# A change to a kernel

A Trainium2 kernel in raw Bass. Each change is traced through the code before it is run; then its result is given, and at the end why.

## The inputs

From the reference program:

~~~python
D_MODEL = 1024
BATCH = 1
SEQ = 512
DEPTH = 2
N_MIXERS = 2
N_CONV = (DEPTH + 1) // 2
N_ATTN = DEPTH // 2
CONV_WIDTH = 31
N_HEADS = 8
HEAD_DIM = D_MODEL // (2 * N_HEADS)
V_DIM = 2 * HEAD_DIM
Q_BLOCK = 128
NUM_BUCKETS = 32
MAX_EXACT = NUM_BUCKETS // 2
MAX_DISTANCE = 128
D_FF = int(math.ceil(8 * D_MODEL / 3 / 256) * 256)
PLE_DIM = 256
EPS = 1e-6
CHUNK = 64
A_HEADS = 8
A_HEAD_DIM = 64
A_WIDTH = A_HEADS * A_HEAD_DIM
IDX_HEADS = 8
IDX_DIM = 64
TOPK_MAX = 256
B_WIDTH = 512
B_GROUPS = 8
SHORT_CONV = 3
C_WIDTH = 512
POOL_WINDOWS = (2, 4, 8, 16)
C_GROUPS = len(POOL_WINDOWS)
C_GROUP_DIM = C_WIDTH // C_GROUPS
D_HEADS = 8
D_NOPE = 64
D_ROPE = 32
D_V = 64
Q_LORA = 384
KV_LORA = 256
ROPE_BASE = 10000.0
D_FF_2 = 2816
FFN_CONV = 3
LN_EPS = 1e-5
RMS_EPS = 1e-6
DN_ALPHA = (2 * DEPTH) ** 0.25
DN_BETA = (8 * DEPTH) ** -0.25
NEG = -1e30
EVEN_IN = sum(EVEN_SIZES)
EVEN_OUT = A_WIDTH + B_WIDTH
ODD_SIZES = (C_WIDTH, Q_LORA, KV_LORA, D_ROPE)
N_ODD = DEPTH // 2
def setup_inputs(seed=0):
    out = dict(first_inputs(seed))
    for name, value in second_inputs(seed + 1).items():
        if name != "x":
            out[name + "_2"] = value
    return out
def setup_inputs(seed=0):
    import zlib
    import numpy as np
    out = dict(_drawn_inputs(seed))
    spreads = {}
    factors = {'attn_lambda_k2': 2.992,
     'ple_norm_g': 3.713,
     'ada_b_2': 3.18,
     'ln_mix_g_2': 3.728,
     'ln_mix_b_2': 3.979,
     'ln_ffn_g_2': 3.982,
     'ln_ffn_b_2': 4.013,
     'q_norm_g_2': 8.0,
     'w_uq_2': 4.317,
     'kv_norm_g_2': 8.0}
    for name, (base, spread) in spreads.items():
        noise = np.random.default_rng([zlib.crc32(name.encode()), seed]).standard_normal(out[name].shape)
        drawn = base * np.exp(spread * noise) if base else spread * noise
        out[name] = __import__('jax').numpy.asarray(drawn.astype(out[name].dtype))
    for name, factor in factors.items():
        out[name] = (out[name] * factor).astype(out[name].dtype)
    return out
~~~

## The kernel

This version passes the check below. Parts that the changes do not touch are left out, as marked.

~~~python
import math
from contextlib import ExitStack
import concourse.bass as bass
import numpy as np
from concourse import mybir
F32 = mybir.dt.float32
F32R = mybir.dt.float32r
ALU = mybir.AluOpType
ACT = mybir.ActivationFunctionType
AX = mybir.AxisListType
P = 128
S = 512
D = 1024
DC = D // P
# ... lines 15 to 17 left out
HC = FC // 2
CONV = 31
PE_TAPS = (6, 6, 6, 6, 6, 6, 6, 18)
SIDE_TAPS = (7, 7, 7, 7, 7, 7, 7, 5)
PLE = 256
HEADS = 8
LAMBDA_INIT = 0.8 - 0.6 * math.exp(-0.3)
BUCKETS = 32
DN_ALPHA = 4 ** 0.25
EPS_RMS, EPS_LN = 1e-6, 1e-5
NEG = -1e30
# ... lines 29 to 31 left out
QK_DIM = NOPE + ROPE
# ... lines 33 to 45 left out
PARAM_AT, _n = {}, 0
for _name, _w in PARAM_WIDTHS:
    PARAM_AT[_name] = _n
    _n += _w
N_PARAMS = _n
# ... lines 51 to 56 left out
N_CONSTS = _n
# ... lines 58 to 117 left out
class Step:
    def __init__(self, first, counter=None, unroll=0):
        self.first, self.counter, self.unroll = first, counter, unroll
    def at(self, f):
        if self.counter is None:
            return f(self.first)
        return f(self.first) + self.counter * (f(self.first + self.unroll) - f(self.first))
def run_steps(engine, n, body, unroll=4, peel=0, tail=0):
# ... lines 126 to 139 left out
    def next(self, sem, n=1):
        self.seen[sem.name] = self.seen.get(sem.name, 0) + n
        return self.seen[sem.name]
    def take(self, sem, n):
        return self.next(sem, n) - n
class Chain:
    def __init__(self, engine, sem):
        self.engine, self.sem = engine, sem
        self.base = self.local = 0
        self.per, self.step_base = 0, 0
    def begin(self, per):
        self.base += self.local
        self.local, self.per = 0, per
# ... lines 153 to 160 left out
    def __call__(self, instruction, open_=0):
# ... lines 162 to 164 left out
def build(nc, a, out):
    stages, landed_due, tiles_after, split_no, slot_width, hi_free = plan_slots()
    n_slots = len(slot_width)
    with ExitStack() as ctx:
# ... lines 169 to 175 left out
        def sem(name):
            return ctx.enter_context(nc.semaphore(name))
# ... lines 178 to 181 left out
        u_hi, u_lo = sb("u_hi", DC * S, F32R), sb("u_lo", DC * S, F32R)
# ... lines 183 to 186 left out
        par = sb("par", N_PARAMS)
        con = sb("con", N_CONSTS)
# ... lines 189 to 193 left out
        ps = ctx.enter_context(nc.psum_tensor("ps", [P, 8, S], F32))
        bias_rows = nc.dram_tensor("bias_rows", [HEADS, 640], F32).ap()
        def chunk(t, c, n=1):
            return t[:, c * S:(c + n) * S]
        def pcol(name, i=0):
            at = PARAM_AT[name] + i
            return par[:, at:at + 1]
# ... lines 201 to 211 left out
        ident, flip, ones, ones64 = const("ident"), const("flip"), const("ones"), const("ones64")
        key_fold, chunkmask, ahead = const("key_fold"), const("chunkmask"), const("ahead")
        eps_rms, eps_ln = con[:, CONST_AT["eps"]:CONST_AT["eps"] + 1], con[:, CONST_AT["eps"] + 1:CONST_AT["eps"] + 2]
        sq = [chunk(tmp, 0), chunk(tmp, 1)]
        sum1, sum2 = chunk(tmp, 2), chunk(tmp, 3)
        rinv = [chunk(tmp, 4), chunk(tmp, 5)]
# ... lines 218 to 224 left out
        v_sb = arena[:, 0:4096]
# ... lines 226 to 254 left out
        early_taps, late_taps = sum(PE_TAPS[:5]), sum(PE_TAPS[5:])
        diag_early, diag_late = arena[:, DC * S:DC * S + early_taps * P], act[:, diag_at:diag_at + late_taps * P]
        pe_base = [sum(PE_TAPS[:c]) for c in range(DC)]
        side_base = [sum(SIDE_TAPS[:c]) for c in range(DC)]
        side_adds = [sum(SIDE_TAPS[:c]) - c for c in range(DC + 1)]
        def tap_diag(c, t):
            at = pe_base[c] + t
            src, at = (diag_early, at) if c < 5 else (diag_late, at - early_taps)
            return src[:, at * P:(at + 1) * P]
        def tap_columns(c0, c1):
            at = PARAM_AT["conv_dw_w"]
            return [par[:, at + c * CONV:at + c * CONV + PE_TAPS[c]] for c in range(c0, c1)]
# ... lines 267 to 270 left out
        def even_k(g):
            return [rinv[0], rinv[1], sum1, sum2][g // 2] if g % 2 else chunk(act, E_K + g // 2)
# ... lines 273 to 275 left out
        index_raw = rinv[0]
# ... lines 277 to 281 left out
        rowsum = small[:, 40:48]
        rowinv = small[:, 48:56]
        lam = small[:, 56:64]
        cond = small[:, 0:8]
        qkv_root, value_root = sum2, small[:, 8:12]
# ... lines 287 to 293 stand in the diff
        bias_stored = sem("bias_stored")
        out_stored = sem("out_stored")
        tile_done = sem("tile_done")
        tile_used = sem("tile_used")
        h_ready = sem("h_ready")
        squared = sem("squared")
        summed = sem("summed")
        stat_done = sem("stat_done")
# ... lines 302 to 314 left out
        rinv_done = sem("rinv_done")
        t_ready = sem("t_ready")
        hi_done = sem("hi_done")
        x_ready = sem("x_ready")
# ... lines 319 to 326 left out
        diag_early_built, diag_late_built = sem("diag_early_built"), sem("diag_late_built")
# ... lines 328 to 337 left out
        cond_ready = sem("cond_ready")
        gate_scaled = sem("gate_scaled")
        d_chain, a_chain = sem("d_chain"), sem("a_chain")
        qk_normed = sem("qk_normed")
        ln_done = sem("ln_done")
        bias_in = sem("bias_in")
        bias_mm = sem("bias_mm")
        bias_sb = sem("bias_sb")
        lam_in = sem("lam_in")
        lam_mm = sem("lam_mm")
        lam_exp = sem("lam_exp")
# ... lines 349 to 370 left out
            "diff": dict(heads=HEADS, comps=2, norm=True),
            "dsa": dict(heads=HEADS, comps=1, norm=False),
            "mla": dict(heads=HEADS, comps=1, norm=False),
        }
        block = ctx.enter_context(nc.Block())
# ... lines 376 to 387 stand in the diff
                    s = (k0 + st.first) % RING
                    if k0 + st.first >= RING:
                        sp.wait_ge(tile_done, st.at(lambda j: tiles_after[k0 + j - RING]))
                    for dst, src in sources(st, raw[s]):
                        sp.dma_start(dst, src).then_inc(landed[s], 16)
                if only is not None:
                    body(Step(only))
                    return
                run_steps(sp, slots, body, unroll, peel=4)
            def columns(w, st, f, width=256):
                w = w.rearrange("(c p) n -> p c n", p=P)
                if st.counter is None:
# ... lines 400 to 405 left out
            def pair(wa, wb, at_a=0, at_b=0, kb=DC):
                def f(st, slot):
                    return [
                        (k_by(slot[:, 0:DC * P], DC, P), columns(wa, st, lambda j: at_a + j * P, P)),
                        (k_by(slot[:, DC * P:], kb, P), columns(wb, st, lambda j: at_b + j * P, P)),
                    ]
                return f
            def ffn(i, gate, up, dn, at_b=0):
                for z, part in enumerate("ab"):
# ... lines 415 to 421 stand in the diff
            sp.dma_start(p_sb[:, 0:2 * S].rearrange("p (c n) -> p c n", c=2), a["p_t"][0].rearrange("(c p) n -> p c n", p=P)).then_inc(p_landed, 16)
            ffn(0, a["ffn_w_gate"][0], a["ffn_w_up"][0], a["ffn_w_down"][0])
            load("ple0", pair(a["ple_w_gate"][0], a["ple_w_proj"][0], kb=2))
            w = a["attn_w_qkv"]
            def load_unit(u):
                name = QKV_UNITS[u]
                j = int(name[-1])
                load(name, pair(w, w, j * P, D + j * P) if name.startswith("qk") else plain(w, 2 * D + j * 256))
            def load_bias(hd):
                if hd >= 2:
                    sp.wait_ge(max_done, 2 * NB * (hd - 1))
                sp.dma_start(bias_tab[hd % 2], bass.AP(bias_rows.tensor, hd * 640, [[1, P], [1, S]])).then_inc(bias_landed[hd % 2], 16)
            for u in range(4):
                load_unit(u)
            sp.wait_ge(bias_stored, 16)
            sp.wait_ge(mod_ready, n.next(mod_ready))
# ... lines 438 to 448 left out
            sp.wait_ge(tile_done, stages["wo"][2] + 1)
            sp.dma_start(p_sb[:, 0:2 * S].rearrange("p (c n) -> p c n", c=2), a["p_t"][1].rearrange("(c p) n -> p c n", p=P)).then_inc(p_landed, 16)
            ffn(1, a["ffn_w_gate"][1], a["ffn_w_up"][1], a["ffn_w_down"][1])
            load("ple1", pair(a["ple_w_gate"][1], a["ple_w_proj"][1], kb=2))
            def load_rows(heads):
                for g in heads:
                    r = distance_rows(g)
                    sp.dma_start(even_q(g)[r], a["position"][r, 0:S]).then_inc(rows_landed, 16)
                    sp.dma_start(even_k(g)[r], a["position"][r, (1 + g) * S:(2 + g) * S]).then_inc(rows_landed, 16)
# ... lines 458 to 460 left out
            def key_and_w(st, slot):
                to = slot[:, 0:DC * 136].rearrange("p (c n) -> p c n", c=DC)
# ... lines 463 to 466 left out
            sp.wait_ge(mod_ready, n.next(mod_ready))
            sp.dma_start(slopes, a["late"][:, 0:HEADS * P]).then_inc(tables_landed, 16)
            load("e_qk", plain(w, 0))
            sp.wait_ge(scores_ready, 8 * HEADS + 3 * HEADS)
# ... lines 471 to 473 left out
            load("e_gate", plain(w, 2120))
            load("e_out", plain(a["ev_w_out"]))
            sp.wait_ge(tile_done, stages["e_out"][2] + 1)
            sp.dma_start(rope_tab, a["late"][:, HEADS * P:]).then_inc(tables_landed, 16)
            ffn(2, a["ffn_w_up2"][0], a["ffn_w_up2"][0], a["ffn_w_down2"][0], at_b=FF)
            load("o_in", plain(a["od_w_in"]))
            load("o_uq", plain(a["w_uq"], 0, 3))
            load("o_ukv", lambda st, slot: [(k_by(slot, 2, D), a["w_ukv"].rearrange("(c p) n -> p c n", p=P))])
            load("o_pool", lambda st, slot: [(k_by(slot, 4, P), a["pool_w"].rearrange("g c d -> c g d"))])
            load("o_out", plain(a["od_w_out"]))
            ffn(3, a["ffn_w_up2"][1], a["ffn_w_up2"][1], a["ffn_w_down2"][1], at_b=FF)
            for c in range(DC):
                sp.wait_ge(h_out, c + 1)
                sp.dma_start(out[c * P:(c + 1) * P], chunk(h, c)).then_inc(out_stored, 16)
            sp.wait_ge(out_stored, 16 * DC)
        @block.tensor
# ... lines 490 to 496 stand in the diff
                pe.wait_ge(w_ready, st.at(lambda j: split_no[k0 + j]))
                return w_hi[k % HI_RING], w_lo[k % RING]
            def raw_slot(name, j=0):
                k = stages[name][0] + j
# ... lines 501 to 559 left out
            def stage_down(name):
                t0 = stages[name][2]
                x0 = n.take(x_ready, HC)
# ... lines 563 to 572 left out
            def rms_stat(adds=9):
                n.take(squared, DC)
                pe.wait_ge(summed, n.next(summed, adds))
                pe.matmul(ps[:, 4], ones, sum2, start=True, stop=True).then_inc(stat_done, 1)
# ... lines 577 to 670 left out
            def qkv_attention():
                G = HEADS
                first = stages["qk0"][2]
                x0 = n.take(x_ready, DC)
                l0, s0, q0 = n.take(ln_done, G), n.take(scaled, 4 * G), n.take(squared, G)
# ... lines 676 to 789 left out
                pe.wait_ge(ln_done, l0 + G)
                for j in range(1, 4):
                    w = slot_of("wo", Step(j))
                    for i in range(2):
                        bank = open_tile(first_wo, Step(j), 2, i)
# ... lines 795 to 806 stand in the diff
                    pe.wait_ge(diag_early_built if c == 0 else diag_late_built, 5 if c == 0 else 3)
                if c >= 2:
                    pe.wait_ge(pe_taps_used, c - 1)
                for t in range(PE_TAPS[c]):
                    mm = pe.matmul(ps[:, 4 + c % 2], tap_diag(c, t), conv_in[c % 3][:, t:t + S], start=t == 0, stop=t == PE_TAPS[c] - 1)
                mm.then_inc(pe_taps_done, 1)
            stage_gemm("pw1", behind=lambda c: pe_taps(c - 1) if c else None)
            pe_taps(DC - 1)
            ln_stat(chunk(conv_out, DC - 1), lambda: pe.wait_ge(h_ready, DC), adds=16)
            stage_gemm("pw2")
            for i in range(2):
                for part in "ab":
                    stage_gemm(f"up{i}{part}", wait=part == "a", stat=rms_stat if part == "a" else None)
                    stage_down(f"down{i}{part}")
                pe.wait_ge(p_ready, i + 1)
                stage_gemm(f"ple{i}", (xu, lambda k: (chunk(p_hi, k), chunk(p_lo, k))), kc=(DC, 2), stat=rms_stat)
# ... lines 823 to 920 left out
        def _(dve):
# ... lines 922 to 930 left out
            def sums_begin(ln):
                dve.memset(sum2, 0.0).then_inc(summed, 1)
                if ln:
                    dve.memset(sum1, 0.0).then_inc(summed, 1)
                return n.take(summed, 16 if ln else 9), n.take(squared, DC)
            def sums_add(st, base, src, ln):
                s0, q0 = base
                if ln:
                    dve.wait_ge(summed, st.at(lambda j: s0 + 2 + 2 * j))
                    dve.tensor_tensor(sum1, sum1, src, ALU.add).then_inc(summed, 1)
                dve.wait_ge(squared, st.at(lambda j: q0 + j + 1))
                if not ln:
                    dve.wait_ge(summed, st.at(lambda j: s0 + 1 + j))
                dve.tensor_tensor(sum2, sum2, sq[st.first % 2], ALU.add).then_inc(summed, 1)
            def low(t, hi, lo, count):
                dve.wait_ge(hi_done, count)
                dve.tensor_tensor(lo, t, hi.bitcast(F32), ALU.subtract).then_inc(x_ready, 1)
# ... lines 948 to 964 stand in the diff
                n.take(x_ready, 0 if last else DC)
                def centre(c):
                    link(dve.scalar_tensor_tensor(chunk(src, c), ps[:, 4], -1.0 / D, chunk(src, c), ALU.mult, ALU.add))
                def operand_low(c):
                    dve.wait_ge(hi_done, i0 + c + 1)
                    dve.tensor_tensor(chunk(u_lo, c), full, chunk(u_hi, c).bitcast(F32), ALU.subtract).then_inc(x_ready, 1)
# ... lines 971 to 974 left out
                link(dve.scalar_tensor_tensor(var, ps[:, 5], 1.0 / D, rinv[1], ALU.mult, ALU.subtract))
# ... lines 976 to 979 left out
                dve.wait_ge(rinv_done, n.next(rinv_done))
                for c in range(DC):
                    dve.tensor_tensor(chunk(src, c), chunk(src, c), root, ALU.mult).then_inc(xn_ready, 1)
# ... lines 983 to 997 left out
            def residual(name, bias=None, gate=None, first=True, sums=True, scaled=False, gain=None, between=None):
                t0 = stages[name][2]
                ln = gate is not None
                base = sums_begin(False) if sums and not ln else None
                if ln and sums:
                    q0 = n.take(squared, DC)
# ... lines 1004 to 1051 left out
                if gain:
                    for c in range(DC):
                        body(Step(c))
                    i0, _ = n.take(hi_done, DC), n.take(x_ready, DC)
# ... lines 1056 to 1094 left out
            def up_stage(i, part):
                t0 = stages[f"up{i}{part}"][2]
                a0, y0, i0, x0 = [n.take(s_, HC) for s_ in (act_done, t_ready, hi_done, x_ready)]
# ... lines 1098 to 1120 left out
            def up_conv_stage(i, layer, part):
                t0 = stages[f"up{i}{part}"][2]
                a0, i0, x0 = n.take(act_done, 3 * HC), n.take(hi_done, HC), n.take(x_ready, HC)
# ... lines 1124 to 1145 left out
            def ple_stage(i, sums):
# ... lines 1147 to 1149 left out
                if sums:
                    base = sums_begin(False)
# ... lines 1152 to 1164 left out
                if sums:
                    for j in range(DC):
                        body(Step(j))
                    i0, _ = n.take(hi_done, DC), n.take(x_ready, DC)
# ... lines 1169 to 1186 left out
            def qkv_attention():
# ... lines 1188 to 1190 left out
                i0 = n.take(hi_done, G)
# ... lines 1192 to 1281 left out
            def attention(kind, beside=None):
# ... lines 1283 to 1287 left out
                i0, x0 = [n.take(s_, G if norm else G // 2) for s_ in (hi_done, x_ready)]
# ... lines 1289 to 1305 left out
                for g in range(G + 4 if norm else G + 3):
                    if C == 2 and g == G:
                        mix(G - 1)
                    if g < G:
                        for i in range(4 * C):
# ... lines 1311 to 1317 left out
                            if kind == "dsa":
                                if i == 0 and g >= 2:
                                    dve.wait_ge(turned, t0 + 4 * (g - 1))
                                dve.tensor_tensor_reduce(probs(kind, g, 0, b), bank, masks[:, b * S:b * S + (b + 1) * P], -1.0, 3e38,
                                                         ALU.add, ALU.min, nmax[:, i:i + 1]).then_inc(max_done, 1)
# ... lines 1323 to 1337 left out
                    if norm and 0 <= g - 4 < G:
                        low_u(g - 4, i0 + g - 3, act_tmp[g % 2])
                    if not norm and g % 2 == 0 and g >= 4:
                        low_u(out0 + g // 2 - 2, i0 + g // 2 - 1, act_tmp[g // 2 % 2])
                    if 0 <= g - 2 < G:
                        dve.wait_ge(o_done, o0 + g - 1)
                        if kind == "diff":
                            if g >= 4:
                                dve.wait_ge(x_ready, x0 + g - 3)
                            dve.tensor_copy(act_tmp[g % 2], ps[:, 2]).then_inc(o_copied, 1)
                        elif g % 2 == 1:
                            if g >= 7:
                                dve.wait_ge(x_ready, x0 + (g - 3) // 2 - 1)
                            dve.tensor_copy(act_tmp[(g - 3) // 2 % 2], ps[:, 2]).then_inc(o_copied, 1)
                    if norm and 0 <= g - 3 < G:
# ... lines 1353 to 1380 stand in the diff
            a0 = n.take(act_done, DC)
            base = sums_begin(True)
            link.begin(0)
            def conv_gate(c):
                bank = one_tile(t0 + 2 * c)
# ... lines 1386 to 1389 left out
                link(dve.scalar_tensor_tensor(conv_in[c % 3][:, CONV - 1:], bank, pcol("conv_b_pw1", c),
                                              act_tmp[c % 2], ALU.add, ALU.mult))
                dve.sem_inc(tile_used, 2)
                dve.sem_inc(conv_in_ready, 1)
            def conv_taps(c):
                cin, y = conv_in[c % 3], chunk(conv_out, c)
                taps = range(PE_TAPS[c], CONV - SIDE_TAPS[c])
# ... lines 1397 to 1399 left out
                for k, t in enumerate(taps):
# ... lines 1401 to 1407 left out
                    else:
                        if k == 1:
                            dve.wait_ge(pe_taps_done, c + 1)
                        to = y if k == (len(taps) - 1) // 2 * 2 else acc
# ... lines 1412 to 1455 left out
            i0, _ = n.take(hi_done, DC), n.take(x_ready, DC)
# ... lines 1457 to 1521 left out
            i0, _ = n.take(hi_done, 4), n.take(x_ready, 4)
# ... lines 1523 to 1549 left out
            def pool_means(g):
                win = WINDOWS[g]
                src, k = pool_in[g], 1
                while k < win:
# ... lines 1554 to 1556 left out
                    src, k = dst, 2 * k
# ... lines 1558 to 1597 left out
            i0, _ = n.take(hi_done, 4), n.take(x_ready, 4)
            n.take(t_ready, 4)
            def pooled(g):
                if g == 0:
                    t0 = stages["o_pool"][2]
                    for i in range(4):
                        dve.tensor_scalar(pool_in[i][:, 16:], one_tile(t0 + i), pcol("pool_scale", i), None, ALU.mult).then_inc(t_ready, 1)
                    dve.wait_ge(t_ready, n.seen["t_ready"])
# ... lines 1606 to 1617 left out
        def _(pool):
            inverses = [0]
            def low_halves(name, first, last):
                k0 = stages[name][0]
                def body(st):
                    j = first + st.first
                    at = lambda x: k0 + first + x
                    r, width = (k0 + j) % RING, slot_width[k0 + j]
                    pool.wait_ge(w_rounded, st.at(lambda x: split_no[at(x)]))
                    pool.tensor_tensor(w_lo[r][:, 0:width], raw[r][:, 0:width], w_hi[(k0 + j) % HI_RING][:, 0:width].bitcast(F32),
                                       ALU.subtract).then_inc(w_ready, 1)
                run_steps(pool, last - first, body, 4, tail=1 if name == "o_in" else 0)
# ... lines 1630 to 1636 left out
            def side_sums(c):
                acc = side_acc[c % 2]
                for i in range(1, SIDE_TAPS[c]):
                    m = side_adds[c] + i - 1
                    pool.wait_ge(side_ready, side_base[c] + i + 1)
# ... lines 1642 to 1660 stand in the diff
                    continue
                if name in QKV_UNITS[2:]:
                    continue
                if name == "wo":
                    after = (QKV_UNITS + ("wo", "wo"))[2:]
                    for i in range(HEADS + 1):
                        units = head_units(i)
                        nexts = [after[QKV_UNITS.index(u)] for u in units]
                        if len(units) == 2:
                            low_halves(nexts[0], 0, 1)
                        if i >= 1:
                            normalise("diff", (i - 1,))
                        if nexts[-1] == "wo":
                            low_halves("wo", i - HEADS + 1, i - HEADS + 2)
                        else:
                            low_halves(nexts[-1], 0, 1)
# ... lines 1677 to 1684 left out
        def _(sc):
# ... lines 1686 to 1690 left out
            def squares(wait, src, ln, loop=True):
                s0 = n.take(summed, DC - 1 if ln else 9)
                def body(st):
                    wait(st)
                    if loop or st.first >= 2:
                        sc.wait_ge(summed, st.at(lambda j: s0 + (j - 1 if ln else j)))
                    sc.activation(sq[st.first % 2], chunk_at(src, st, lambda j: j), ACT.Square).then_inc(squared, 1)
                if loop:
                    run_steps(sc, DC, body, 4)
                else:
                    for c in range(DC):
                        body(Step(c))
            def split(k):
                st, f = (Step(0), lambda _: k) if isinstance(k, int) else k
                slot = f(st.first)
                if slot >= n_slots or split_no[slot] == 0:
                    return
                if slot >= HI_RING:
                    sc.wait_ge(tile_done, st.at(lambda j: hi_free[f(j)]))
                sc.wait_ge(landed[slot % RING], st.at(lambda j: landed_due[f(j)]))
                width = slot_width[slot]
                sc.activation(w_hi[slot % HI_RING][:, 0:width], raw[slot % RING][:, 0:width], ACT.Copy).then_inc(w_rounded, 1)
# ... lines 1713 to 1715 left out
            def high(dst, src):
                sc.activation(dst, src, ACT.Copy).then_inc(hi_done, 1)
            def ln_table_ahead():
                sc.preload_act_table_set("natural_log")
            def residual(name, ln, per=2, gain=None):
# ... lines 1721 to 1726 left out
                if gain is None:
                    squares(wait, h, ln, loop=False)
                else:
                    s0 = n.take(summed, 9)
                    n.take(x_ready, DC)
                    for c in range(DC):
                        if c == DC - 1:
                            sc.wait_ge(tile_done, t0 + DC)
                            for k in range(DC):
                                if k == DC - 1:
                                    sc.wait_ge(tile_used, BANKS + t0 + DC)
                                sc.activation(chunk(u_hi, k), chunk(h, k), ACT.Copy, scale=pcol(gain[0], gain[1] + k)).then_inc(hi_done, 1)
                        else:
                            wait(Step(c))
                        sc.wait_ge(summed, s0 + c)
                        sc.activation(sq[c % 2], chunk(h, c), ACT.Square).then_inc(squared, 1)
                split_after(name, Step(DC // per - 1))
                if gain is not None:
                    link.begin(0)
                    sc.wait_ge(stat_done, n.next(stat_done))
                    inverse_root(ps[:, 4], 1.0 / D, eps_rms, rinv[0])
# ... lines 1748 to 1758 stand in the diff
                inverse_root(ps[:, 4], 1.0 / D, eps_rms, rinv[0])
                n.take(x_ready, DC)
                for c in range(DC):
                    sc.wait_ge(t_ready, n.next(t_ready))
                    high(chunk(u_hi, c), sq[c % 2])
            def ln(eps, src, func, gain, shift, then=None, last=False):
                link.begin(0)
                sc.wait_ge(stat_done, n.next(stat_done))
                sc.activation(rinv[1], ps[:, 4], ACT.Square, scale=1.0 / D).then_inc(mean_done, 1)
                sc.wait_ge(var_done, n.next(var_done))
                link(sc.activation(sum2, sum2, ACT.Ln, bias=eps))
                sc.activation(ps[:, 6], sum2, ACT.Exp, scale=-0.5).then_inc(rinv_done, 1)
                x0 = n.take(x_ready, 0 if last else DC)
                for c in range(DC):
                    sc.wait_ge(xn_ready, n.next(xn_ready))
                    x = chunk(src, c)
                    if last:
                        sc.activation(x, x, func, bias=shift(c), scale=gain(c)).then_inc(h_out, 1)
                        continue
                    link(sc.activation(chunk(u_hi, c), x, func, bias=shift(c), scale=gain(c)))
                    if c:
                        sc.wait_ge(x_ready, x0 + c)
                    sc.activation(ps[:, 7], x, func, bias=shift(c), scale=gain(c)).then_inc(hi_done, 1)
# ... lines 1782 to 1786 left out
            def operand(c, src, func, bias, scale=1.0):
# ... lines 1788 to 1791 left out
                sc.activation(chunk(u_hi, c), src, func, bias=bias, scale=scale).then_inc(hi_done, 1)
            def to_mixer(c, sh, scl):
                operand(c, chunk(h, c), ACT.Identity, mod[:, sh + c:sh + c + 1], mod[:, scl + c:scl + c + 1])
            def mixer_ln(i, name, at):
                column = lambda t: lambda c: t[:, i * DC + c:i * DC + c + 1]
                def new_h(c):
                    sc.activation(chunk(h, c), chunk(h, c), ACT.Identity, bias=pcol(f"{name}_b", at + c), scale=pcol(f"{name}_g", at + c)).then_inc(h_new, 1)
# ... lines 1799 to 1860 left out
            def attention(kind, beside=None):
# ... lines 1862 to 1868 left out
                for g in range(G + 4 if norm else G + 3):
                    if g < G:
# ... lines 1871 to 1875 left out
                        for i in range(4 * C):
                            comp, b = i // 4, i % 4
                            sc.wait_ge(max_done, n.next(max_done))
                            to = probs(kind, g, comp, b)
# ... lines 1880 to 1906 left out
            def qkv_attention():
# ... lines 1908 to 1913 left out
                def exps(g, blocks):
                    if blocks[0] == 0 and g > 0:
                        sc.wait_ge(inv_done, g)
                    for b in blocks:
                        for comp in range(2):
                            i = 4 * comp + b
                            to = probs("diff", g, comp, b)
# ... lines 1921 to 1930 left out
                for i in range(G + 3):
# ... lines 1932 to 1937 left out
                    if i < G:
                        if i > 0:
                            sc.wait_ge(qk_stat, 2 * i)
                        for t in range(2):
                            sc.wait_ge(tile_used, BANKS + stages[f"qk{i}"][2] + t + 1)
                            sc.activation(sq[t], q_chunk(8 * t + i), ACT.Square).then_inc(qk_squared, 1)
# ... lines 1944 to 1960 left out
                    if 0 <= i - 2 < G:
                        sc.wait_ge(o_copied, n.next(o_copied))
                        sc.activation(chunk(act, 8 + i - 2), act_tmp[i % 2], ACT.Square).then_inc(squared, 1)
                    if 0 <= i - 3 < G:
                        g = i - 3
                        sc.wait_ge(stat_done, st0 + g + 1)
                        link(sc.activation(chunk(act, 8 + g), ps[:, 2], ACT.Ln, bias=eps_rms, scale=1.0 / P))
                        sc.sem_inc(ln_done, 1)
                    if i < G:
                        for t in range(2):
                            sc.activation(rinv[t], rinv[t], ACT.Exp, scale=-0.5).then_inc(qk_root, 1)
                    if 0 <= i - 3 < G:
                        root = chunk(act, 8 + i - 3)
                        sc.activation(root, root, ACT.Exp, scale=-0.5).then_inc(rinv_done, 1)
                    if i - 3 >= G - 2:
# ... lines 1976 to 1991 stand in the diff
                sc.wait_ge(h_ready, n.next(h_ready))
                sc.wait_ge(summed, s0 + 2 * c)
                sc.activation(sq[c % 2], chunk(conv_out, c), ACT.Square).then_inc(squared, 1)
            for c in range(DC):
# ... lines 1996 to 1998 left out
                split_after("pw1", Step(c))
# ... lines 2000 to 2002 left out
                for i in range(SIDE_TAPS[c]):
                    tap = pcol("conv_dw_w", c * CONV + CONV - SIDE_TAPS[c] + i)
                    x = conv_in[c % 3][:, CONV - SIDE_TAPS[c] + i:CONV - SIDE_TAPS[c] + i + S]
                    m = side_adds[c] + i - 1
                    if i == 0:
                        if c >= 2:
                            sc.wait_ge(side_used, c - 1)
                        sc.activation(side_acc[c % 2], x, ACT.Identity, bias=pcol("conv_dw_b", c), scale=tap).then_inc(side_ready, 1)
                        continue
                    if m >= 3:
                        sc.wait_ge(side_added, m - 2)
                    sc.activation(side_prod[m % 3], x, ACT.Copy, scale=tap).then_inc(side_ready, 1)
# ... lines 2015 to 2020 stand in the diff
                swiglu(i, "a")
                sc.wait_ge(p_landed, 16 * (i + 1))
                sc.activation(p_hi[:], p_sb[:, 0:2 * S], ACT.Copy).then_inc(p_rounded, 1)
                for j in range(DC):
# ... lines 2025 to 2028 left out
                residual(f"down{i}b", False, 1, gain=("ple_norm_g", i * DC))
# ... lines 2030 to 2037 left out
                def square(c):
                    sc.wait_ge(tile_used, BANKS + t0 + 2 * c + 2)
                    sc.wait_ge(summed, s0 + c)
                    sc.activation(sq[c % 2], chunk(h, c), ACT.Square).then_inc(squared, 1)
# ... lines 2042 to 2049 left out
                for c in range(DC):
# ... lines 2051 to 2054 left out
                    sc.activation(chunk(u_hi, c), chunk(h, c), ACT.Copy, scale=pcol("attn_norm_g", c)).then_inc(hi_done, 1)
# ... lines 2056 to 2058 left out
                sc.wait_ge(stat_done, n.next(stat_done))
# ... lines 2060 to 2076 left out
            for t in range(8):
                bank, to = tile_ready(Step(0), lambda _: stages["e_qk"][2] + t), even_q if t < 4 else even_k
# ... lines 2079 to 2140 left out
            y0, x0 = n.take(t_ready, 4), n.take(x_ready, 4)
# ... lines 2142 to 2154 left out
def constant_arrays():
    p = np.arange(P)
    ident = np.eye(P, dtype=np.float32)
# ... lines 2158 to 2168 left out
    consts = np.ascontiguousarray(np.concatenate(cols, axis=1), dtype=np.float32)
# ... lines 2170 to 2173 left out
    scale = np.float32(QK_DIM ** -0.5)
# ... lines 2175 to 2191 left out
    bucket_of = (np.arange(BUCKETS + 1)[:, None] == bucket[None, :]).astype(np.float32)
    return {"consts": consts, "late": late, "position": position, "bucket_of": bucket_of}
def kernel(**inputs):
# ... lines 2195 to 2210 left out
    lam = np.zeros((P, 4), np.float32)
# ... lines 2212 to 2251 left out
~~~

## The check

Each version is built for the chip and then run in the instruction-level simulator with its race detector on. The run must end, and the outputs must be finite and agree with the reference within bounds. A version can fail by a data race, a semaphore race, a deadlock, NaN or inf, wrong values, a read of memory that it has not written, or a refusal by the build. The simulator fills memory that was never written with NaN and refuses most reads of bytes that still belong to an earlier tile.

## Change 1, to the kernel above

~~~diff
--- before.py
+++ after.py
@@ -287,7 +287,8 @@
         landed = [sem(f"weights_landed{s}") for s in range(RING)]
         ada_landed = [sem(f"ada_landed{s}") for s in range(2)]
         inputs_landed = sem("inputs_landed")
-        x_landed = sem("x_landed")
+        x_landed = [sem(f"x_landed{c}") for c in range(DC)]
+        par_landed, con_landed = sem("par_landed"), sem("con_landed")
         p_landed = sem("p_landed")
         bias_landed = [sem(f"bias_landed{s}") for s in range(2)]
         tables_landed = sem("tables_landed")
@@ -376,12 +377,11 @@
         @block.sync
         def _(sp):
             n = Tally()
-            sp.dma_start(par[:], a["params"]).then_inc(inputs_landed, 16)
-            sp.dma_start(con[:], a["consts"]).then_inc(inputs_landed, 16)
             for c in range(DC):
-                sp.dma_start(chunk(h, c), a["x_t"][c * P:(c + 1) * P]).then_inc(x_landed, 16)
-            sp.dma_start(v_sb[0:BUCKETS, 0:HEADS], a["rel_bias"]).then_inc(inputs_landed, 16)
-            sp.dma_start(v_sb[0:BUCKETS + 1, 8:648], a["bucket_of"]).then_inc(inputs_landed, 16)
+                sp.dma_start(chunk(h, c), a["x_t"][c * P:(c + 1) * P]).then_inc(x_landed[c], 16)
+                if c == 3:
+                    sp.dma_start(con[:], a["consts"]).then_inc(con_landed, 16)
+            sp.dma_start(par[:], a["params"]).then_inc(par_landed, 16)
             def load(name, sources, unroll=4, only=None):
                 k0, slots, _ = stages[name]
                 def body(st):
@@ -415,7 +415,11 @@
                     first = z * HC * P
                     load(f"up{i}{part}", pair(gate, up, first, at_b + first))
                     load(f"down{i}{part}", plain(dn[first:first + HC * P], 0, HC, P))
-            load("pw1", pair(a["conv_w_pw1"], a["conv_w_pw1"], 0, D))
+            for j in range(DC):
+                load("pw1", pair(a["conv_w_pw1"], a["conv_w_pw1"], 0, D), only=j)
+                if j == 0:
+                    sp.dma_start(v_sb[0:BUCKETS, 0:HEADS], a["rel_bias"]).then_inc(inputs_landed, 16)
+                    sp.dma_start(v_sb[0:BUCKETS + 1, 8:648], a["bucket_of"]).then_inc(inputs_landed, 16)
             sp.wait_ge(bias_sb, 1)
             sp.dma_start(bias_rows, act[0:HEADS, 20 * S:20 * S + 640]).then_inc(bias_stored, 16)
             load("pw2", plain(a["conv_w_pw2"]))
@@ -490,7 +494,7 @@
         def _(pe):
             n = Tally()
             pe.sem_inc(tile_used, BANKS)
-            pe.wait_ge(inputs_landed, 64)
+            pe.wait_ge(con_landed, 16)
             def slot_of(name, st):
                 k0 = stages[name][0]
                 k = k0 + st.first
@@ -795,12 +799,13 @@
                         for k in range(DC):
                             mm = product(bank, plain_cols(w, i, k), xu(k), k == 0, k == DC - 1)
                         mm.then_inc(tile_done, 1)
+            rms_stat(adds=8)
+            pe.wait_ge(inputs_landed, 32)
             pe.wait_ge(bias_in, n.next(bias_in))
             pe.matmul(ps[0:HEADS, 6], v_sb[0:BUCKETS + 1, 0:HEADS], v_sb[0:BUCKETS + 1, 8:520], start=True, stop=True)
-            pe.matmul(ps[0:HEADS, 7, 0:P], v_sb[0:BUCKETS + 1, 0:HEADS], v_sb[0:BUCKETS + 1, 520:648], start=True, stop=True).then_inc(bias_mm, 1)
+            pe.matmul(ps[0:HEADS, 7, 0:P], v_sb[0:BUCKETS + 1, 0:HEADS], v_sb[0:BUCKETS + 1, 520:648], start=True, stop=True)
             pe.wait_ge(lam_in, 1)
-            pe.matmul(ps[:, 5, 0:2], ones[0:64, :], lam[0:64, 0:2], start=True, stop=True).then_inc(lam_mm, 1)
-            rms_stat()
+            pe.matmul(ps[:, 7, 256:258], ones[0:64, :], lam[0:64, 0:2], start=True, stop=True).then_inc(bias_mm, 1)
             def pe_taps(c):
                 pe.wait_ge(conv_in_ready, c + 1)
                 if c in (0, 5):
@@ -948,17 +953,20 @@
             def low_u(c, count, t=None):
                 low(sq[c % 2] if t is None else t, chunk(u_hi, c), chunk(u_lo, c), count)
             def rms_apply(gain, gain_at):
+                full = [ps[:, 6], ps[:, 7]]
                 i0, x0 = n.take(hi_done, DC), n.take(x_ready, DC)
                 n.take(t_ready, DC)
                 dve.wait_ge(rinv_done, n.next(rinv_done))
                 for c in range(DC + 1):
                     if c < DC:
-                        if c >= 2 or x0:
-                            dve.wait_ge(x_ready, x0 + max(c - 1, 0))
-                        dve.scalar_tensor_tensor(sq[c % 2], chunk(h, c), pcol(gain, gain_at + c), rinv[0],
+                        if c == 1:
+                            dve.wait_ge(lam_exp, 1)
+                        if c >= 2:
+                            dve.wait_ge(x_ready, x0 + c - 1)
+                        dve.scalar_tensor_tensor(full[c % 2], chunk(h, c), pcol(gain, gain_at + c), ps[:, 5],
                                                  ALU.mult, ALU.mult).then_inc(t_ready, 1)
                     if c >= 1:
-                        low_u(c - 1, i0 + c)
+                        low_u(c - 1, i0 + c, full[(c - 1) % 2])
             def ln_apply(src, last=False):
                 var, root, full = sum2, ps[:, 6], ps[:, 7]
                 i0 = n.take(hi_done, 0 if last else DC)
@@ -1353,28 +1361,29 @@
                         dve.wait_ge(rinv_done, n.next(rinv_done))
                         o = act_tmp[(g - 3) % 2]
                         dve.scalar_tensor_tensor(o, o, lam[:, 7:8], rinv[(g - 3) % 2], ALU.mult, ALU.mult).then_inc(t_ready, 1)
-            dve.wait_ge(inputs_landed, 64)
-            dve.memset(v_sb[BUCKETS:BUCKETS + 1, 0:HEADS], NEG).then_inc(bias_in, 1)
+            n.take(summed, 8)
+            q0 = n.take(squared, DC)
+            dve.wait_ge(squared, q0 + 1)
+            dve.tensor_copy(sum2, sq[0]).then_inc(summed, 1)
+            for c in range(1, DC):
+                dve.wait_ge(squared, q0 + c + 1)
+                dve.wait_ge(summed, c)
+                dve.tensor_tensor(sum2, sum2, sq[c % 2], ALU.add).then_inc(summed, 1)
+            dve.wait_ge(par_landed, 16)
             lq = PARAM_AT["lambda"]
             link(dve.tensor_scalar(pcol("q_norm_g"), pcol("q_norm_g"), 64 ** -0.5, None, ALU.mult))
             link(dve.tensor_tensor(lam[:, 0:1], par[:, lq:lq + 1], par[:, lq + 1:lq + 2], ALU.mult))
             dve.tensor_tensor(lam[:, 1:2], par[:, lq + 2:lq + 3], par[:, lq + 3:lq + 4], ALU.mult).then_inc(lam_in, 1)
+            dve.wait_ge(inputs_landed, 32)
+            dve.memset(v_sb[BUCKETS:BUCKETS + 1, 0:HEADS], NEG).then_inc(bias_in, 1)
             dve.wait_ge(bias_mm, 1)
             link(dve.tensor_copy(act[0:HEADS, 20 * S:21 * S], ps[0:HEADS, 6]))
             dve.tensor_copy(act[0:HEADS, 21 * S:21 * S + P], ps[0:HEADS, 7, 0:P]).then_inc(bias_sb, 1)
-            dve.wait_ge(lam_exp, 1)
+            dve.wait_ge(bias_sb, 1)
+            rms_apply("conv_norm_g", 0)
             link(dve.tensor_tensor(lam[:, 4:5], lam[:, 3:4], lam[:, 2:3], ALU.subtract))
             link(dve.tensor_scalar(lam[:, 6:7], lam[:, 4:5], LAMBDA_INIT, None, ALU.subtract))
             link(dve.tensor_scalar(lam[:, 7:8], pcol("sub_norm_g"), 1.0 - LAMBDA_INIT, None, ALU.mult))
-            base = sums_begin(False)
-            for c in range(DC):
-                sums_add(Step(c), base, chunk(h, c), False)
-            for c in range(5, DC):
-                at, n_ = (pe_base[c] - early_taps) * P, PE_TAPS[c]
-                dve.tensor_tensor(diag_late[:, at:at + n_ * P].rearrange("p (t n) -> p t n", t=n_),
-                                  ident.unsqueeze(1).to_broadcast([P, n_, P]),
-                                  tap_columns(c, c + 1)[0].unsqueeze(2).to_broadcast([P, n_, P]), ALU.mult).then_inc(diag_late_built, 1)
-            rms_apply("conv_norm_g", 0)
             for i in range(3):
                 link(dve.memset(conv_in[i][:, 0:CONV - 1], 0.0))
             t0 = stages["pw1"][2]
@@ -1642,19 +1651,27 @@
                     if m:
                         pool.wait_ge(side_added, m)
                     pool.tensor_tensor(acc, acc, side_prod[m % 3], ALU.add).then_inc(side_added, 1)
-            pool.wait_ge(inputs_landed, 64)
+            def build_taps(c, out, done):
+                n_ = PE_TAPS[c]
+                pool.tensor_tensor(out.rearrange("p (t n) -> p t n", t=n_),
+                                   ident.unsqueeze(1).to_broadcast([P, n_, P]),
+                                   tap_columns(c, c + 1)[0].unsqueeze(2).to_broadcast([P, n_, P]), ALU.mult).then_inc(done, 1)
+            low_halves("pw1", 0, 1)
+            pool.wait_ge(con_landed, 16)
+            pool.wait_ge(par_landed, 16)
             for c in range(5):
-                at, n_ = pe_base[c] * P, PE_TAPS[c]
-                pool.tensor_tensor(diag_early[:, at:at + n_ * P].rearrange("p (t n) -> p t n", t=n_),
-                                   ident.unsqueeze(1).to_broadcast([P, n_, P]),
-                                   tap_columns(c, c + 1)[0].unsqueeze(2).to_broadcast([P, n_, P]), ALU.mult).then_inc(diag_early_built, 1)
-            low_halves("pw1", 0, 2)
+                build_taps(c, diag_early[:, pe_base[c] * P:(pe_base[c] + PE_TAPS[c]) * P], diag_early_built)
+                if c == 1:
+                    low_halves("pw1", 1, 2)
             for c in range(DC):
                 if c < DC - 2:
                     low_halves("pw1", c + 2, c + 3)
                 else:
                     low_halves("pw2", c + 2 - DC, c + 3 - DC)
                 side_sums(c)
+                if c in (1, 2, 3):
+                    at = pe_base[c + 4] - early_taps
+                    build_taps(c + 4, diag_late[:, at * P:(at + PE_TAPS[c + 4]) * P], diag_late_built)
             low_halves("pw2", 2, 4)
             for name, (_, slots, _) in stages.items():
                 if name in UNSPLIT or name in ("pw1", "pw2"):
@@ -1748,11 +1765,11 @@
             def splits(name):
                 for j in range(stages[name][1]):
                     split_after(name, Step(j))
-            def inverse_root(src, scale, eps, to, done=rinv_done, mark=None):
+            def inverse_root(src, scale, eps, to, done=rinv_done, mark=None, root=None):
                 link(sc.activation(to, src, ACT.Ln, bias=eps, scale=scale))
                 if mark is not None:
                     sc.sem_inc(mark, 1)
-                sc.activation(to, to, ACT.Exp, scale=-0.5).then_inc(done, 1)
+                sc.activation(to if root is None else root, to, ACT.Exp, scale=-0.5).then_inc(done, 1)
             def rms():
                 link.begin(0)
                 sc.wait_ge(stat_done, n.next(stat_done))
@@ -1976,16 +1993,26 @@
                         finished(i - 3)
                 inverses[0] += G
             items, inverses = [0], [0]
-            sc.wait_ge(inputs_landed, 64)
-            sc.activation(cond, par[:, PARAM_AT["c"]:PARAM_AT["c"] + DC], ACT.Silu).then_inc(cond_ready, 1)
-            sc.wait_ge(lam_mm, 1)
-            sc.activation(lam[:, 2:4], ps[:, 5, 0:2], ACT.Exp).then_inc(lam_exp, 1)
             ln_table_ahead()
-            sc.wait_ge(x_landed, 16 * DC)
-            squares(lambda st: None, h, False, loop=False)
+            n.take(summed, 8)
+            for c in range(DC):
+                sc.wait_ge(x_landed[c], 16)
+                if c >= 2:
+                    sc.wait_ge(summed, c - 1)
+                sc.activation(sq[c % 2], chunk(h, c), ACT.Square).then_inc(squared, 1)
             split(0)
-            split(1)
-            rms()
+            link.begin(0)
+            sc.wait_ge(stat_done, n.next(stat_done))
+            sc.wait_ge(con_landed, 16)
+            inverse_root(ps[:, 4], 1.0 / D, eps_rms, sum1, root=ps[:, 5])
+            sc.wait_ge(bias_mm, 1)
+            sc.activation(lam[:, 2:4], ps[:, 7, 256:258], ACT.Exp).then_inc(lam_exp, 1)
+            n.take(x_ready, DC)
+            for c in range(DC):
+                sc.wait_ge(t_ready, n.next(t_ready))
+                high(chunk(u_hi, c), ps[:, 6 + c % 2])
+                if c == 1:
+                    split(1)
             sigmoid = gates("pw1", ACT.Sigmoid, 1, biased=True)
             s0 = n.take(summed, 16)
             def conv_square(c):
@@ -2015,6 +2042,7 @@
             conv_square(DC - 2)
             conv_square(DC - 1)
             ln(eps_rms, conv_out, ACT.Silu, lambda c: pcol("conv_ln_g", c), lambda c: pcol("conv_ln_b", c))
+            sc.activation(cond, par[:, PARAM_AT["c"]:PARAM_AT["c"] + DC], ACT.Silu).then_inc(cond_ready, 1)
             residual("pw2", False, gain=("ffn_norm_g", 0))
             for i in range(2):
                 ada_load(i, Step(0), lambda j: j)
~~~

### Trace

1. Hunks, in order.
   - Semaphores: `x_landed` becomes eight; `par_landed` and `con_landed` are new; `inputs_landed` now covers two DMAs.
   - SP: x chunks first, `con` after chunk 3, then `par`; pw1 is loaded with `only=j`, and the two `v_sb` DMAs follow slot 0.
   - PE: the first wait is `con_landed`; `rms_stat(adds=8)` moves ahead of the bias matmuls; the lambda sum moves from bank 5 to `ps[:, 7, 256:258]`; `bias_mm` moves to that matmul.
   - DVE: `rms_apply` uses banks 6 and 7 and root bank 5; sums are seeded by a copy; diag_late building is removed.
   - Pool: `build_taps` builds both diag tables.
   - ACT: `inverse_root` gains `root`; the prologue is rewritten; the `cond` Silu follows the conv norm.

2. Who orders `par` and `con` now that the 64-count waits are gone? PE waits `con_landed` 16 before `ones`. Pool waits both before `ident` and `tap_columns`. DVE waits `par_landed` before scaling `q_norm_g`. ACT waits `con_landed` before `eps_rms`. ACT has no `par_landed` wait, but its first reads of `par` come after `t_ready`, which DVE increments after that wait. DVE gets `con` through `rinv_done`. Each semaphore has one DMA and is awaited at its full 16, so no partial count can satisfy a wait.

3. x and the squares. ACT waits `x_landed[c]` 16, then squares chunk c into `sq[c % 2]`. At c=2 it waits `summed` 1, the copy that read `sq[0]`; at c=7 it waits `summed` 6, the add of c=5, which read `sq[1]`. DVE: copy gives 1; c=1 waits squared 2, summed 1; c=7 waits squared 8, summed 7, giving 8. PE waits `n.next(summed, 8)` = 8. DVE and ACT also take 8, so the later `sums_begin(True)` base is 8 on all three. `sum2` is written by the copy before any read. DVE's own reads of `h` follow squared 8, hence all eight DMAs.

4. Could SP deadlock before the bias rows? `load(..., only=0)` issues slot 0, then both `v_sb` DMAs are issued before any slot that needs `tile_done`. PE waits `inputs_landed` 32 and `bias_in`. DVE increments `lam_in`, waits 32, then increments `bias_in`; its earlier wait is only `par_landed` and the squares. PE then waits `lam_in`, already given. SP's `bias_sb` wait comes after all eight pw1 loads, as it did. The load order and slot numbers are unchanged, and `Step(j)` has no counter, so each source column is direct. No cycle.

5. Root path. `inverse_root(ps[:, 4], ..., sum1, root=ps[:, 5])`: the Ln writes `sum1` under `link`, Exp reads `sum1` and writes bank 5 with `rinv_done`. DVE waits `rinv_done` before reading `ps[:, 5]`. The operand pair is SBUF `h` plus one PSUM tensor, which respects the one-PSUM-input rule in the Trainium skill's PSUM page, and the written tiles are fp32. `sum1` is next written by `sums_begin(True)`, after `rinv_done`. PE writes bank 5 next in `pe_taps(1)`, behind `conv_in_ready`, which DVE raises after the whole `rms_apply`.

6. Banks 6 and 7 in the loop. c=0: DVE passes `bias_sb` 1, so its own bias reads are over, and writes bank 6; t_ready 1. c=1: it waits `lam_exp` 1, then writes bank 7 while ACT reads bank 6; `low_u(0)` waits `hi_done` i0+1 before reading bank 6. c=2: it waits `x_ready` x0+1, then writes bank 6 while ACT may read bank 7; `low_u(1)` waits `hi_done` i0+2. c=7: it waits x0+6 and writes bank 7, which `low_u(5)` finished reading. c=8: only `low_u(7)`, after i0+8. DVE and ACT never touch one of these banks together, and each reuse follows both readers.

7. The `lam_exp` wait: does it deadlock with ACT? ACT does the lambda Exp before its first `t_ready` wait, and needs only `bias_mm`. PE reaches `bias_mm` without needing DVE's `rms_apply`. It closes. Then `lam[:, 3:4]` is read after `rms_apply`, behind that same wait.

8. Bank 7 holds two results. The third matmul has `start=True` on the bank where the 128 bias columns lie. The PSUM page says the flag clears bits, not data, so `ps[0:HEADS, 7, 0:P]` survives. The one increment on the last matmul covers all three, since matmuls complete in program order.

9. Bank 7 readers: are they ordered? After `bias_mm`, DVE copies bank 6 and then `ps[0:HEADS, 7, 0:P]`, while ACT reads `ps[:, 7, 256:258]`. Nothing orders these two reads, and both touch quadrant 0. That same page counts simultaneous reads from two engines as a collision. In bytes they are disjoint and both are reads, so this is no ordinary data race. In time, DVE spends a 512-column copy on bank 6 first, with a linked completion, while ACT reads two columns as soon as it is past its root. If ACT has its root ready by `bias_mm`, its read ends well before DVE reaches bank 7. The root is two 512-column activations after `stat_done`; over that span PE runs a 512-column and a 128-column matmul and the lambda one, after waits for late DMAs and a memset. An overlap is possible but narrow; this stays the open risk.

10. Pool order. `low_halves("pw1", 0, 1)` needs `split(0)`, issued by ACT before `stat_done`. Five early builds follow; after c=1, pw1 slot 1 needs `split(1)`, issued after the second `high`, which does not depend on Pool. Late builds: side loop c=1 builds 5, c=2 builds 6, c=3 builds 7 (18 taps, offset 12, to 30 = `late_taps`). `pe_taps(5)` waits 3 on `diag_late_built`. Side sums 1 to 3 need conv inputs 1 to 3, whose taps use only the early table, so no circle forms. The late region was live from before pw1 in the passing kernel, so conv-time buffers do not overlap it.

11. `cond` now comes after ACT's conv norm. Its consumers are left out. `ada_load` is issued on ACT only after `residual("pw2")`, so ada weights cannot be used earlier; an unseen earlier wait is not assumed. The `lam_mm` semaphore is merely idle.

12. Weighing. The counts agree, the transitive waits cover `par`, `con` and `h`, and no cycle appears. The riskiest new access is bank 7's shared reading by ACT and DVE; its later write is closed by `dve.wait_ge(lam_exp, 1)`, and the reads are disjoint and probably apart in time. Should it fail, a bank conflict is the likely form. The forecast is a pass.

Verdict before the run: it passes the check (chance of passing: 69 in 100).

### Result

The version failed with a data race.

~~~text
PsumBankConflict: PSUM bank conflict (core 0): DVE READ(ps) and the earlier Activation READ(ps) both use PSUM bank 7, partitions 0-31, and nothing orders them: the earlier instruction is Activation instruction #12 and engine DVE is only synchronized with Activation instructions through #8.
Prior Instruction I-16790 : ACT Activation wait:S[bias_mm]>=1 out=[dt.float32@small_73_set+58:[[64, 128], [1, 2]]] in=[dt.float32@ps_set+3840:[[4096, 128], [1, 2]], 0, 1, 0] func=ActivationFunctionType.Exp  update:S[lam_exp]++1
Current Instruction I-10297 : DVE TensorCopy wait:S[d_chain]>=3 out=[dt.float32@act_62_set+10752:[[11264, 8], [1, 128]]] in=[dt.float32@ps_set+3584:[[4096, 8], [1, 128]]]  update:S[bias_sb]++1
~~~

## Trying a fix

Step 9 found it: Activation #12 is the lambda Exp, reading bank 7 from ps column 3840; DVE's copy reads from 3584 and knows Activation only through #8, the eighth square. The copy must wait for lam_exp, which no later DVE work feeds.

~~~diff
--- before.py
+++ after.py
@@ -1379,4 +1379,5 @@
             dve.wait_ge(bias_mm, 1)
             link(dve.tensor_copy(act[0:HEADS, 20 * S:21 * S], ps[0:HEADS, 6]))
+            dve.wait_ge(lam_exp, 1)
             dve.tensor_copy(act[0:HEADS, 21 * S:21 * S + P], ps[0:HEADS, 7, 0:P]).then_inc(bias_sb, 1)
             dve.wait_ge(bias_sb, 1)
~~~

The Exp increments lam_exp on completion, so its bank 7 read precedes DVE's copy. ACT reaches that Exp through stat_done, con_landed and bias_mm, none of which needs bias_sb or rms_apply, so the earlier wait closes no cycle. The wait inside rms_apply becomes redundant and harmless. No count changes. The remaining risk is a later fault hidden by this stop, likely in the moved tap building or in left-out consumers. Chance of passing: 83 in 100.

The patched version passed the check.

The run confirms that, with `dve.wait_ge(lam_exp, 1)` ahead of the bank 7 copy, the whole check passes; the patched version was not run on a chip. The patch cures the fault: the order it adds is the one missing. It gives up any overlap of that copy with ACT's lambda Exp, so `bias_sb` now also waits for ACT's root. An untested alternative is ACT waiting `bias_sb` before that Exp.

## Why change 1 failed

The deciding rule is in the Trainium skill's PSUM page: two engines may not access one bank and quadrant at once, reads against reads and disjoint columns included. Before the change the lambda sum lay in `ps[:, 5, 0:2]` and the bias tail in bank 7, so the separate banks protected the two readers and no order between them was needed.

On a chip an actual overlap raises `PSUM_COLLISION` and can return wrong data. The program allows it; whether the timings meet was not run.

The trace in hindsight. Step 9 found the exact pair and cited the collision rule, but left it as an open risk; the trace then passed the version because an overlap was "possible but narrow". The assumption was that likely timing could stand in for an order. Two printed facts show that no order was there: both readers wait on `bias_mm`, and DVE's wait on `lam_exp` came after its bank 7 copy. Step 9's "so this is no ordinary data race" is true of the bytes but decided nothing: in PSUM the check also goes by bank and partitions, and it failed the version with a data race.

Step 12's "the reads are disjoint and probably apart in time" repeats the error.

Steps 6 and 8 hold; step 6 speaks of the `rms_apply` loop alone, and the bank 7 copy comes before that loop.

To carry over. When two engines access one PSUM bank in the same 32-partition quadrant, look for a chain of semaphore waits that orders the accesses, even read against read on disjoint columns. Estimated timing is no substitute for that wait.
